# A change to a kernel

A Trainium2 kernel in Tile. Each change is traced through the code before it is run; then its result is given, and at the end why.

## The inputs

From the reference program:

~~~python
D_MODEL = 1024
BATCH = 1
SEQ = 512
DEPTH = 2
GRID_W = 64
CTX_LEN = 256
ROPE_THETA = 10000.0
EPS = 1e-6
Q_BLOCK = 128
MLA_HEADS = 4
MLA_Q_RANK = 256
MLA_KV_RANK = 128
MLA_NOPE = 64
MLA_ROPE = 32
MLA_V = 64
DIFF_HEADS = 4
DIFF_QK = 32
DIFF_V = 2 * DIFF_QK
GQA_HEADS = 8
GQA_KV_HEADS = 2
GQA_DIM = 64
GQA_GROUP = GQA_HEADS // GQA_KV_HEADS
MIX_WIDTH = MLA_HEADS * MLA_V + DIFF_HEADS * DIFF_V + GQA_HEADS * GQA_DIM
FFN_HIDDEN = -(-8 * D_MODEL // (3 * 256)) * 256
IN_SIZES = (
    MLA_Q_RANK,
    MLA_KV_RANK + MLA_ROPE,
    DIFF_HEADS * 2 * DIFF_QK,
    DIFF_HEADS * 2 * DIFF_QK,
    DIFF_HEADS * DIFF_V,
    GQA_HEADS * GQA_DIM,
    GQA_KV_HEADS * GQA_DIM,
    GQA_KV_HEADS * GQA_DIM,
)
IN_WIDTH = sum(IN_SIZES)
MLA_SCALE = 1.0 / math.sqrt(MLA_NOPE + MLA_ROPE)
DIFF_SCALE = 1.0 / math.sqrt(DIFF_QK)
GQA_SCALE = 1.0 / math.sqrt(GQA_DIM)
kernel_name = "hymba_style_mla_diff_gqa_dit_block"
_drawn_inputs = setup_inputs
def setup_inputs(seed: int = 0) -> dict:
    key = jax.random.key(seed)
    ks = iter(jax.random.split(key, 32))
    def nrm(shape, scale):
        return jax.random.normal(next(ks), shape, jnp.float32) * scale
    def gain(shape):
        return 1.0 + 0.05 * jax.random.normal(next(ks), shape, jnp.float32)
    D = D_MODEL
    return {
        "x": nrm((BATCH, SEQ, D), 1.0),
        "c": nrm((BATCH, D), 1.0),
        "ctx": nrm((BATCH, CTX_LEN, D), 1.0),
        "c_ctx": nrm((D,), 1.0),
        "w_ada": nrm((DEPTH, D, 6 * D), 0.5 * D ** -0.5),
        "b_ada": nrm((DEPTH, 6 * D), 0.01),
        "g_attn_pre": gain((DEPTH, D)),
        "g_attn_post": gain((DEPTH, D)),
        "w_in": nrm((DEPTH, D, IN_WIDTH), D ** -0.5),
        "g_mla_q": gain((DEPTH, MLA_Q_RANK)),
        "w_mla_qb": nrm((DEPTH, MLA_Q_RANK, MLA_HEADS * (MLA_NOPE + MLA_ROPE)), MLA_Q_RANK ** -0.5),
        "g_mla_kv": gain((DEPTH, MLA_KV_RANK)),
        "w_mla_kvb": nrm((DEPTH, MLA_KV_RANK, MLA_HEADS * (MLA_NOPE + MLA_V)), MLA_KV_RANK ** -0.5),
        "lambda_q1": nrm((DEPTH, DIFF_QK), 0.1),
        "lambda_k1": nrm((DEPTH, DIFF_QK), 0.1),
        "lambda_q2": nrm((DEPTH, DIFF_QK), 0.1),
        "lambda_k2": nrm((DEPTH, DIFF_QK), 0.1),
        "g_diff_sub": gain((DEPTH, DIFF_V)),
        "g_gqa_q": gain((DEPTH, GQA_DIM)),
        "g_gqa_k": gain((DEPTH, GQA_DIM)),
        "w_out": nrm((DEPTH, MIX_WIDTH, D), MIX_WIDTH ** -0.5),
        "g_ffn_pre": gain((DEPTH, D)),
        "g_ffn_post": gain((DEPTH, D)),
        "w_ffn_gate": nrm((DEPTH, D, FFN_HIDDEN), D ** -0.5),
        "w_ffn_up": nrm((DEPTH, D, FFN_HIDDEN), D ** -0.5),
        "w_ffn_down": nrm((DEPTH, FFN_HIDDEN, D), FFN_HIDDEN ** -0.5),
    }
def setup_inputs(seed=0):
    import zlib
    import numpy as np
    out = dict(_drawn_inputs(seed))
    spreads = {}
    factors = {'g_attn_pre': 3.248,
     'g_attn_post': 2.794,
     'g_mla_q': 8.0,
     'g_mla_kv': 7.177,
     'lambda_q1': 7.352,
     'lambda_k1': 8.0,
     'lambda_q2': 7.781,
     'lambda_k2': 6.442,
     'g_diff_sub': 3.172,
     'g_gqa_q': 8.0,
     'g_gqa_k': 8.0,
     'g_ffn_post': 2.901}
    for name, (base, spread) in spreads.items():
        noise = np.random.default_rng([zlib.crc32(name.encode()), seed]).standard_normal(out[name].shape)
        drawn = base * np.exp(spread * noise) if base else spread * noise
        out[name] = __import__('jax').numpy.asarray(drawn.astype(out[name].dtype))
    for name, factor in factors.items():
        out[name] = (out[name] * factor).astype(out[name].dtype)
    return out
~~~

## The kernel

This version passes the check below. Parts that the changes do not touch are left out, as marked.

~~~python
import math
from contextlib import ExitStack
import numpy as np
import concourse.bass as bass
import concourse.tile as tile
from concourse import mybir
from concourse._compat import with_exitstack
from concourse.masks import make_identity
F32 = mybir.dt.float32
F32R = mybir.dt.float32r
AF = mybir.ActivationFunctionType
ALU = mybir.AluOpType
AX = mybir.AxisListType
D = 1024
SEQ = 512
CTX = 256
DEPTH = 2
GRID_W = 64
EPS = 1e-6
FF = 2816
NH = FF // 128
NK = D // 128
NL = SEQ // 128
NT = NL + CTX // 128
T = SEQ + CTX
# ... lines 26 to 29 left out
C_DQ, C_DK, C_QM, N1W = 0, 256, 512, 896
C_GQ, C_GK, C_KN, N2W = 0, 512, 640, 896
Y_DIFF, Y_MLA, Y_GQA = 0, 512, 0
W_QA, W_KVA, W_DQ, W_DV, W_GQ, W_GK = 0, 256, 416, 928, 1184, 1696
def _body(nc, tc, es, I, out):
    def pool(name, bufs=1, **kw):
        return es.enter_context(tc.tile_pool(name=name, bufs=bufs, **kw))
    cst = pool("cst")
    stat = pool("stat", 10)
# ... lines 39 to 46 stand in the diff
    mm = nc.tensor.matmul
# ... lines 48 to 57 stand in the diff
    V.memset(mhalf, -0.5)
    sel = cst.tile([128, 2, 2], F32, name="sel")
    V.memset(sel, 0.0)
    V.memset(sel[:, 0, 0:1], 1.0)
    V.memset(sel[:, 1, 1:2], 1.0)
    ropeS = cst.tile([128, NL, 2, 16], F32, name="ropeS")
    ropeL = cst.tile([128, NL, 2, 32], F32, name="ropeL")
    sc = cst.tile([128, 2, NK], F32, name="sc")
    mod_d = [drp.tile([2, 6, D], F32, name=f"mod{l}") for l in range(DEPTH)]
    x_d = [drp.tile([T, D], F32, name=f"xd{i}") for i in range(3)]
    def x_src(stage, t):
        if stage == 0:
            return I["x"][0, t * 128:(t + 1) * 128, :] if t < NL else \
                I["ctx"][0, (t - NL) * 128:(t - NL + 1) * 128, :]
        return x_d[stage - 1][t * 128:(t + 1) * 128, :]
    def split_h(eng, out_h, src):
        if eng == "a":
            A.copy(out=out_h, in_=src)
        elif eng == "g":
            G.tensor_scalar(out=out_h, in0=src, scalar1=1.0, scalar2=0.0, op0=ALU.mult, op1=ALU.add)
        else:
            V.tensor_copy(out=out_h, in_=src)
    def split_l(out_l, src, h, eng="v"):
        e = V if eng == "v" else G
        e.tensor_tensor(out=out_l, in0=src, in1=h.bitcast(F32), op=ALU.subtract)
    def wunit(nk, n, parts, heng, leng="v", scale=None):
        st = ring.tile([128, 1024], F32, tag="st", name="st", bufs=2)
        stv = st[:, :nk * n].rearrange("p (k n) -> p k n", k=nk)
        for c0, c1, src in parts:
# ... lines 87 to 91 left out
        h = ring.tile([128, 1024], F32R, tag="wh", name="wh", bufs=4)
        lo = ring.tile([128, 1024], F32R, tag="wl", name="wl", bufs=4)
        split_h(heng, h[:, :nk * n], st[:, :nk * n])
        split_l(lo[:, :nk * n], st[:, :nk * n], h[:, :nk * n], leng)
        return (h[:, :nk * n].rearrange("p (k n) -> p k n", k=nk),
                lo[:, :nk * n].rearrange("p (k n) -> p k n", k=nk))
    def mm3(ps, a, b, start, stop):
        mm(ps, lhsT=a[0], rhs=b[0], start=start, stop=False)
        mm(ps, lhsT=a[0], rhs=b[1], start=False, stop=False)
        mm(ps, lhsT=a[1], rhs=b[0], start=False, stop=stop)
    def rms_inv(ss, n, width):
        v = stat.tile([128, 16], F32, tag="v", name="v")
        V.tensor_scalar(out=v[:, :n], in0=ss, scalar1=1.0 / width, scalar2=EPS, op0=ALU.mult, op1=ALU.add)
# ... lines 105 to 128 stand in the diff
        for s in range(nstr):
            mm(ps[:2, :], lhsT=sel[:, s, :], rhs=acc[s], start=(s == 0), stop=(s == nstr - 1))
        ada_post(l, v, c0, ps, rowt)
        yield
    def ada_post(l, v, c0, ps, rowt):
        g = {1: "g_attn_pre", 2: "g_attn_post", 4: "g_ffn_pre", 5: "g_ffn_post"}.get(v)
        for h in range(2):
            x0, x1 = c0 + h * 256, c0 + (h + 1) * 256
# ... lines 137 to 140 left out
            if g is not None:
                dma(out=gr, in_=I[g][l, x0:x1].partition_broadcast(2))
                if v in (1, 4):
                    V.scalar_tensor_tensor(out=row, in0=row, scalar=1.0, in1=gr, op0=ALU.add, op1=ALU.mult)
                else:
                    V.tensor_tensor(out=row, in0=row, in1=gr, op=ALU.mult)
            dma2(out=mod_d[l][:, v, x0:x1], in_=row)
    def load_mod(dst, l, s, v):
# ... lines 149 to 215 stand in the diff
        TQ = NQ * 128
        lam_init = 0.8 - 0.6 * math.exp(-0.3 * l)
        N1 = natp.tile([128, NT, N1W], F32, tag="nat", name="N1")
        N2 = natp.tile([128, NT, N2W], F32, tag="nat", name="N2")
        with ExitStack() as sa:
            att = sa.enter_context(tc.tile_pool(name=f"att{l}", bufs=1, reuse_waits="tile"))
            def a_qk(name, dt=F32R):
                return att.tile([128, T], dt, tag="qk", name=name, bufs=4)
            def a_P(name, dt=F32):
                return att.tile([128, T], dt, tag="P", name=name, bufs=5)
            def a_sm(name="sm"):
                return att.tile([128, 512], F32, tag="sm", name=name, bufs=2)
            def a_OT(name):
                return att.tile([128, T], F32, tag="OT", name=name, bufs=3)
            gd = att.tile([128, 64], F32, name="gd")
            ggq = att.tile([128, 64], F32, name="ggq")
            ggk = att.tile([128, 64], F32, name="ggk")
            gmq = att.tile([128, 2], F32, name="gmq")
            gmk = att.tile([128, 1], F32, name="gmk")
            lamt = a_OT("lamt")[:, :128].rearrange("p (i d) -> p i d", i=4)
            kpn = att.tile([128, NT, 32], F32, name="kpn")
# ... lines 237 to 254 left out
            Vg = att.tile([128, 6, 2, 2, 64], F32R, name="Vg")
            def rope(out4, src4, table, t, H, half, tmps):
                t1, t2 = (x[:, :H * 2 * half].rearrange("p (h a d) -> p h a d", h=H, a=2) for x in tmps)
                c = table[:, t, 0, :].unsqueeze(1).unsqueeze(1).to_broadcast([128, H, 2, half])
                s = table[:, t, 1, :].unsqueeze(1).to_broadcast([128, H, half])
                V.tensor_tensor(out=t1, in0=src4, in1=c, op=ALU.mult)
                V.tensor_tensor(out=t2[:, :, 0, :], in0=src4[:, :, 1, :], in1=s, op=ALU.mult)
                V.tensor_tensor(out=t2[:, :, 1, :], in0=src4[:, :, 0, :], in1=s, op=ALU.mult)
                G.tensor_tensor(out=out4[:, :, 0, :], in0=t1[:, :, 0, :], in1=t2[:, :, 0, :], op=ALU.subtract)
                G.tensor_tensor(out=out4[:, :, 1, :], in0=t1[:, :, 1, :], in1=t2[:, :, 1, :], op=ALU.add)
            def rot(ap, H):
                return ap.rearrange("p (h a d) -> p h a d", h=H, a=2)
            if l == 0:
                later = (x for v in (2, 3, 4) for c0 in (0, 512) for x in ada_mac(
# ... lines 269 to 425 stand in the diff
            LAT, CTXP = 0, 1
            def pieces(n):
                return [(0, n)] if n <= 4 else [(0, 3), (3, 6)]
            def prep(name, n, src, w, evac):
                items = []
                for a, b in pieces(n):
                    def f(a=a, b=b):
                        tr = ps_m(name)
                        for t in range(a, b):
                            nc.tensor.transpose(tr[:w, (t - a) * 128:(t - a + 1) * 128], src(t), ident)
                        evac(tr[:w, :(b - a) * 128], slice(a * 128, b * 128))
# ... lines 437 to 446 left out
                return ring.tile([128, 1024], F32R, tag="wh", name=name, bufs=4)
            def r_l(name):
                return ring.tile([128, 1024], F32R, tag="wl", name=name, bufs=4)
# ... lines 450 to 535 left out
                    def f(a=a, b=b):
                        tr = ps_m("trO")
                        for t in range(a, b):
                            nc.tensor.transpose(tr[:, (t - a) * 128:(t - a + 1) * 128], OT[:, t * 128:(t + 1) * 128],
                                                ident)
                        V.tensor_tensor(out=dst[:, a:b],
                                        in0=tr[:, :(b - a) * 128].rearrange("p (t j d) -> p t j d", t=b - a, j=2),
                                        in1=box["ri"][:, :, a:b].rearrange("p j t -> p t j").unsqueeze(3)
                                        .to_broadcast([128, b - a, 2, 64]), op=ALU.mult)
# ... lines 545 to 551 left out
                        ss = stat.tile([128, 16], F32, tag="ss", name="ss")
# ... lines 553 to 613 left out
                    ch, cl = (ring.tile([128, 1024], F32R, tag="st", name=x, bufs=2)[:, :512] for x in ("ch", "cl"))
# ... lines 615 to 690 left out
            while n < N or ready or due:
# ... lines 692 to 723 left out
                for _ in range(-(-len(side) // nl)):
                    side.pop(0)()
                if norms and not side:
                    norms.pop(0)()
                n += 1
# ... lines 729 to 754 stand in the diff
                for k in (2 * u, 2 * u + 1):
                    mm3(p, (yT[t][:, 0, k, :], yT[t][:, 1, k, :]), (w[0][:, k % 2, :], w[1][:, k % 2, :]),
                        k == 0, k == NK - 1)
            for u in range(4):
                w = w_o(u, 0)
                for t in range(NQ):
                    part(banks[t], t, u, w)
# ... lines 762 to 764 left out
            for t in range(NQ):
# ... lines 766 to 769 left out
                if t == 0:
                    gm, am, bm = md[:, 0], md[:, 1], md[:, 2]
                if t == NL:
                    gm, am, bm = md[:, 3], md[:, 4], md[:, 0]
                if t in (0, NL):
                    load_mod(gm, l, s, 2)
                    load_mod(am, l, s, 4)
                    load_mod(bm, l, s, 3)
# ... lines 778 to 783 stand in the diff
            fa = sf.enter_context(tc.tile_pool(name=f"fa{l}", bufs=8, reuse_waits="tile"))
            aT = []
            with ExitStack() as s1:
                f1 = s1.enter_context(tc.tile_pool(name=f"f1{l}", bufs=1, reuse_waits="tile"))
                def f1t(tag, bufs, w=512):
                    return lambda: f1.tile([128, w], F32, tag=tag, name=tag, bufs=bufs)
                later = iter(()) if last else (
# ... lines 791 to 793 left out
                for ch in range(NH // 2):
                    W = []
# ... lines 796 to 799 left out
                    for jj in range(2):
                        j = 2 * ch + jj
                        if j < 8:
                            a = fa.tile([128, T], F32, tag="a", name="a")
                        else:
                            q, r = divmod(j - 8, 7)
                            if r == 0:
# ... lines 807 to 813 stand in the diff
                        else:
                            groups = [[(0, 4)], [(4, 6)]] if j == 0 else [[(0, 4), (4, 6)]]
                        for grp in groups:
                            for gu in range(2):
                                for k in range(NK):
                                    wh, wl = W[gu][k // 4]
                                    w = [x[:, k % 4, jj * 128:(jj + 1) * 128] for x in (wh, wl)]
# ... lines 821 to 832 stand in the diff
                        next(later, None)
                        next(later, None)
                for _ in later:
                    pass
            with ExitStack() as s2:
                f2 = s2.enter_context(tc.tile_pool(name=f"f2{l}", bufs=1, reuse_waits="tile"))
                yh = f2.tile([128, NT, 512], F32, name="yh")
                md = [f2.tile([128, D], F32, name=f"md{i}") for i in range(3)]
                ss0 = stat.tile([128, 8], F32, tag="ss0", name="ss0", bufs=2)
                if not last:
                    hT = new_hT()
                half = NQ // 2
                for hf in range(2):
# ... lines 846 to 857 stand in the diff
                                                                              hf * 512:(hf + 1) * 512])], "a")
                            for kk in range(2):
                                k = 2 * u + kk
                                sps = []
                                for a in range(0, nb, half):
                                    sp = f2.tile([128, 2, T // 2], F32R, tag="sp", name="sp", bufs=4)
                                    w = half * 128
                                    src = aT[k][:, c0 + a * 128:c0 + a * 128 + w]
# ... lines 866 to 879 left out
                        for i, t in enumerate(ts_):
                            for x in ends:
                                prod(i, *x)
                            if hf == 0:
                                half0(acc[i], yh[:, t, :], ss0[:, t:t + 1])
                                continue
                            s = 0 if t < NL else 1
                            if t in (0, NL):
                                load_mod(md[0], l, s, 5)
                                if not last:
# ... lines 890 to 903 stand in the diff
        inv = (np.float32(10000.0) ** (-np.arange(quarter, dtype=np.float32) / np.float32(quarter))).astype(np.float32)
        t = np.arange(SEQ)
        row, col = (t // GRID_W).astype(np.float32), (t % GRID_W).astype(np.float32)
        ang = np.concatenate([row[:, None] * inv, col[:, None] * inv], axis=-1).astype(np.float32)
        cs = np.stack([np.cos(ang), np.sin(ang)], axis=1).astype(np.float32)
        return np.ascontiguousarray(cs.reshape(NL, 128, 2, rot // 2).transpose(1, 0, 2, 3))
# ... lines 910 to 934 left out
~~~

## The check

Each version is built for the chip and then run in the instruction-level simulator with its race detector on. The run must end, and the outputs must be finite and agree with the reference within bounds. A version can fail by a data race, a semaphore race, a deadlock, NaN or inf, wrong values, a read of memory that it has not written, or a refusal by the build. The simulator fills memory that was never written with NaN and refuses most reads of bytes that still belong to an earlier tile. Tile gives a tile its slot at its first write; tiles of one tag take their slots in the order in which the code first writes them, while other ready work may be reordered; a deadlock over slots is found when the kernel is built.

## Change 1, to the kernel above

~~~diff
--- before.py
+++ after.py
@@ -39,8 +39,6 @@
     ring = pool("ring")
     natp = pool("natp", 2)
     arp = pool("arp", 1)
-    psp = pool("psp", 2, space=bass.MemoryType.PSUM)
-    pmp = pool("pmp", 4, space=bass.MemoryType.PSUM)
     drp = pool("drp", 1, space=bass.MemoryType.DRAM)
     dma = nc.sync.dma_start
     dma2 = nc.gpsimd.dma_start
@@ -48,10 +46,17 @@
     V = nc.vector
     A = nc.scalar
     G = nc.gpsimd
+    psum = {}
+    def psum_scope(stack, name, singles, doubles=0):
+        e = stack.enter_context(tc.tile_pool(name=name, bufs=1, reuse_waits="tile", space=bass.MemoryType.PSUM))
+        psum["m"] = lambda n: e.tile([128, 512], F32, tag="m", name=n, bufs=singles)
+        psum["s"] = lambda n: e.tile([128, 1024], F32, tag="s", name=n, bufs=doubles)
     def ps_s(name):
-        return psp.tile([128, 1024], F32, tag="s", name=name)
+        return psum["s"](name)
     def ps_m(name):
-        return pmp.tile([128, 512], F32, tag="m", name=name)
+        return psum["m"](name)
+    gst = ExitStack()
+    psum_scope(gst, "psg0", 8)
     ident = cst.tile([128, 128], F32, name="ident")
     make_identity(nc, ident)
     mhalf = cst.tile([128, 16], F32, name="mhalf")
@@ -105,24 +110,21 @@
         r = stat.tile([128, 16], F32, tag="r", name="r")
         G.tensor_tensor(out=r[:, :n], in0=v[:, :n], in1=mhalf[:, :n], op=ALU.pow)
         return r
-    def ada_native(l, v, c0, rowt, stt):
-        ps = ps_m(f"ada{l}{v}")
-        for k in range(NK):
-            st = stt()
-            dma(out=st, in_=I["w_ada"][l, k * 128:(k + 1) * 128, v * D + c0:v * D + c0 + 512])
-            mm(ps[:2, :], lhsT=sc[:, :, k], rhs=st, start=(k == 0), stop=(k == NK - 1))
-        ada_post(l, v, c0, ps, rowt)
+    def w_ada(l, v, c0, k):
+        return I["w_ada"][l, k * 128:(k + 1) * 128, v * D + c0:v * D + c0 + 512]
+    def mac(acc, st, k):
+        for s, a in enumerate(acc):
+            c = sc[:, s, k:k + 1]
+            if k == 0:
+                V.tensor_scalar(out=a, in0=st, scalar1=c, scalar2=None, op0=ALU.mult)
+            else:
+                V.scalar_tensor_tensor(out=a, in0=st, scalar=c, in1=a, op0=ALU.mult, op1=ALU.add)
     def ada_mac(l, v, c0, nstr, rowt, stt, acct):
         acc = [acct() for _ in range(nstr)]
         for k in range(NK):
             st = stt()
-            dma(out=st, in_=I["w_ada"][l, k * 128:(k + 1) * 128, v * D + c0:v * D + c0 + 512])
-            for s in range(nstr):
-                c = sc[:, s, k:k + 1]
-                if k == 0:
-                    V.tensor_scalar(out=acc[s], in0=st, scalar1=c, scalar2=None, op0=ALU.mult)
-                else:
-                    V.scalar_tensor_tensor(out=acc[s], in0=st, scalar=c, in1=acc[s], op0=ALU.mult, op1=ALU.add)
+            dma(out=st, in_=w_ada(l, v, c0, k))
+            mac(acc, st, k)
             if k in (2, 5):
                 yield
         ps = ps_m("adr")
@@ -149,67 +151,108 @@
         dma(out=dst, in_=mod_d[l][s, v, :].partition_broadcast(128))
     def new_hT():
         return arp.tile([128, 2, NT, NK, 128], F32R, tag="ar", name="hT")
-    def make_hT(hT, t, xt, tmp, a_mod, b_mod):
+    def row_inv(parts, junk):
         ss = stat.tile([128, 16], F32, tag="ss", name="ss")
-        A.activation(out=tmp, in_=xt, func=AF.Square, accum_out=ss[:, 0:1])
-        r = rms_inv(ss[:, 0:1], 1, D)
-        V.scalar_tensor_tensor(out=tmp, in0=xt, scalar=r[:, 0:1], in1=a_mod, op0=ALU.mult, op1=ALU.mult)
-        V.tensor_tensor(out=tmp, in0=tmp, in1=b_mod, op=ALU.add)
-        tr = ps_s("trx")
-        for k in range(NK):
-            nc.tensor.transpose(tr[:, k * 128:(k + 1) * 128], tmp[:, k * 128:(k + 1) * 128], ident)
-        trv = tr.rearrange("p (k n) -> p k n", k=NK)
-        split_h("a", hT[:, 0, t], trv)
-        split_l(hT[:, 1, t], trv, hT[:, 0, t])
+        for i, x in enumerate(parts):
+            A.activation(out=junk[i], in_=x, func=AF.Square, scale=1.0 / 32, accum_out=ss[:, i:i + 1])
+        return mean_inv(ss[:, 0:1], ss[:, 1:2] if len(parts) > 1 else None)
+    def mean_inv(a, b=None):
+        v = stat.tile([128, 16], F32, tag="v", name="v")
+        if b is None:
+            V.tensor_scalar(out=v[:, 0:1], in0=a, scalar1=EPS, scalar2=None, op0=ALU.add)
+        else:
+            V.tensor_scalar(out=v[:, 0:1], in0=a, scalar1=b, scalar2=EPS, op0=ALU.add, op1=ALU.add)
+        r = stat.tile([128, 16], F32, tag="r", name="r")
+        G.tensor_tensor(out=r[:, 0:1], in0=v[:, 0:1], in1=mhalf[:, 0:1], op=ALU.pow)
+        return r
+    def make_hT(hT, t, xs, tmp, a_mod, b_mod, r=None):
+        halves = [slice(0, 512), slice(512, 1024)]
+        if r is None:
+            r = row_inv(xs, [tmp[:, c] for c in halves])
+        for x, c in zip(xs, halves):
+            V.scalar_tensor_tensor(out=tmp[:, c], in0=x, scalar=r[:, 0:1], in1=a_mod[:, c], op0=ALU.mult, op1=ALU.mult)
+            G.tensor_tensor(out=tmp[:, c], in0=tmp[:, c], in1=b_mod[:, c], op=ALU.add)
+        for i in range(2):
+            tr = ps_m("trx")
+            for k in range(4):
+                nc.tensor.transpose(tr[:, k * 128:(k + 1) * 128], tmp[:, (4 * i + k) * 128:(4 * i + k + 1) * 128], ident)
+            trv = tr.rearrange("p (k n) -> p k n", k=4)
+            ks = slice(4 * i, 4 * i + 4)
+            split_h("a", hT[:, 0, t, ks], trv)
+            split_l(hT[:, 1, t, ks], trv, hT[:, 0, t, ks])
     def half0(ps, yh0, ss):
         A.copy(out=yh0, in_=ps)
-        A.activation(out=ps, in_=ps, func=AF.Square, accum_out=ss)
-    def residual(t, ps, yh0, ss0, g_mod, stage, dst, xt, nx):
+        A.activation(out=ps, in_=ps, func=AF.Square, scale=1.0 / 32, accum_out=ss)
+    def residual(t, ps, yh0, ss0, g_mod, stage, dst, xt, nx, fast=False):
         dma(out=xt, in_=x_src(stage, t))
         ss = stat.tile([128, 16], F32, tag="ss", name="ss")
-        A.activation(out=nx[:, 512:1024], in_=ps, func=AF.Square, accum_out=ss[:, 0:1])
-        V.tensor_tensor(out=ss[:, 1:2], in0=ss[:, 0:1], in1=ss0, op=ALU.add)
-        r = rms_inv(ss[:, 1:2], 1, D)
-        V.scalar_tensor_tensor(out=nx[:, 512:1024], in0=ps, scalar=r[:, 0:1], in1=g_mod[:, 512:1024],
-                               op0=ALU.mult, op1=ALU.mult)
-        V.scalar_tensor_tensor(out=nx[:, 0:512], in0=yh0, scalar=r[:, 0:1], in1=g_mod[:, 0:512],
-                               op0=ALU.mult, op1=ALU.mult)
-        G.tensor_tensor(out=nx, in0=nx, in1=xt, op=ALU.add)
-        if dst is not None:
-            dma2(out=dst, in_=nx)
+        A.activation(out=nx[1], in_=ps, func=AF.Square, scale=1.0 / 32, accum_out=ss[:, 0:1])
+        r = mean_inv(ss[:, 0:1], ss0)
+        for i, y in ((1, ps), (0, yh0)):
+            c = slice(512 * i, 512 * (i + 1))
+            V.scalar_tensor_tensor(out=nx[i], in0=y, scalar=r[:, 0:1], in1=g_mod[:, c], op0=ALU.mult, op1=ALU.mult)
+            e = V if fast else G
+            e.tensor_tensor(out=nx[i], in0=nx[i], in1=xt[:, c], op=ALU.add)
+            if dst is not None:
+                dma2(out=dst[:, c], in_=nx[i])
     with ExitStack() as s0:
         e0 = s0.enter_context(tc.tile_pool(name="e0", bufs=1, reuse_waits="tile"))
+        ones = e0.tile([128, 128], F32, name="ones")
+        V.memset(ones, 1.0)
+        selr = e0.tile([2, 2, 128], F32, name="selr")
+        for i in range(2):
+            V.tensor_copy(out=selr[:, i, :], in_=ident[0:2, i:i + 1].to_broadcast([2, 128]))
         crow = e0.tile([16, 128], F32, name="crow")
         dma(out=crow[0:8], in_=I["c"][0].rearrange("(k p) -> k p", p=128))
         dma(out=crow[8:16], in_=I["c_ctx"].rearrange("(k p) -> k p", p=128))
         psc = ps_m("psc")
         nc.tensor.transpose(psc[:, 0:16], crow, ident[:16, :16])
         A.activation(out=sc.rearrange("p s k -> p (s k)"), in_=psc[:, 0:16], func=AF.Silu)
-        def rowt():
-            return e0.tile([128, 768], F32, tag="row", name="row", bufs=4)
-        def stt():
-            return e0.tile([128, 512], F32, tag="st0", name="st0", bufs=6)
-        mac = (x for c0 in (0, 512) for x in ada_mac(0, 1, c0, 2, rowt, stt, lambda: e0.tile(
-            [128, 512], F32, tag="acc0", name="acc0", bufs=2)))
+        def bc(name, src):
+            t = e0.tile([128, D], F32, name=name)
+            dma(out=t, in_=src.partition_broadcast(128))
+            return t
+        am, bm = ([e0.tile([128, D], F32, name=f"mod_{n}{s}") for s in range(2)] for n in "ab")
+        xts, rinv = {}, {}
+        def load_x(t):
+            xts[t] = e0.tile([128, D], F32, tag="x", name="xt", bufs=3)
+            dma(out=xts[t], in_=x_src(0, t))
         for c0 in (0, 512):
-            next(mac)
-            ada_native(0, 0, c0, rowt, stt)
-            next(mac)
-            next(mac)
+            acc = [e0.tile([128, 512], F32, tag="acc0", name="acc0", bufs=3) for _ in range(2)]
+            ps = ps_m("ada")
+            for k in range(NK):
+                for v in (1, 0):
+                    st = e0.tile([128, 512], F32, tag="st0", name="st0", bufs=5)
+                    dma(out=st, in_=w_ada(0, v, c0, k))
+                    if v:
+                        mac(acc, st, k)
+                    else:
+                        mm(ps[:2, :], lhsT=sc[:, :, k], rhs=st, start=(k == 0), stop=(k == NK - 1))
+            if c0 == 0:
+                gb, b1, b0 = bc("gb", I["g_attn_pre"][0]), bc("b1", I["b_ada"][0, D:2 * D]), bc("b0", I["b_ada"][0, 0:D])
+                V.tensor_scalar(out=b1, in0=b1, scalar1=1.0, scalar2=None, op0=ALU.add)
+                load_x(0)
+            c = slice(c0, c0 + 512)
+            row = e0.tile([2, 512], F32, tag="row", name="row", bufs=2)
+            A.copy(out=row, in_=ps[:2, :])
+            for s in range(2):
+                pa = ps_m("adb")
+                mm(pa, lhsT=ones, rhs=acc[s], start=True, stop=True)
+                V.tensor_tensor(out=am[s][:, c], in0=pa, in1=b1[:, c], op=ALU.add)
+                G.tensor_tensor(out=am[s][:, c], in0=am[s][:, c], in1=gb[:, c], op=ALU.mult)
+                pb = ps_m("adb")
+                mm(pb, lhsT=selr[:, s, :], rhs=row, start=True, stop=True)
+                V.tensor_tensor(out=bm[s][:, c], in0=pb, in1=b0[:, c], op=ALU.add)
         dma(out=ropeS, in_=I["rope_s"])
         dma(out=ropeL, in_=I["rope_l"])
         hT = new_hT()
-        for s in range(2):
-            am = e0.tile([128, D], F32, name=f"am{s}", tag="am", bufs=2)
-            bm = e0.tile([128, D], F32, name=f"bm{s}", tag="bm", bufs=2)
-            for t in (range(NL) if s == 0 else range(NL, NT)):
-                xt = e0.tile([128, D], F32, tag="x", name="xt", bufs=3)
-                dma(out=xt, in_=x_src(0, t))
-                if t in (0, NL):
-                    load_mod(am, 0, s, 1)
-                    load_mod(bm, 0, s, 0)
-                tmp = e0.tile([128, D], F32, tag="xtmp", name="xtmp", bufs=2)
-                make_hT(hT, t, xt, tmp, am, bm)
+        for t in range(NT):
+            if t:
+                load_x(t)
+            tmp = e0.tile([128, D], F32, tag="xtmp", name="xtmp", bufs=2)
+            s = 0 if t < NL else 1
+            xs = [xts[t][:, 0:512], xts[t][:, 512:1024]]
+            make_hT(hT, t, xs, tmp, am[s], bm[s])
     for l in range(DEPTH):
         last = l == DEPTH - 1
         NQ = NL if last else NT
@@ -269,157 +312,157 @@
                     0, v, c0, 2, lambda: a_P("row"), lambda: a_qk("ast", F32)[:, :512], a_sm))
             else:
                 later = iter(())
-            def gemm_chunk(parts_of, n, toks, cols_of, evac, side=True, outer=False):
-                def step(ws, u, t, p, c0, c1):
-                    wh, wl = ws[u]
-                    for k in (2 * u, 2 * u + 1):
-                        mm3(p, (hT[:, 0, t, k, :], hT[:, 1, t, k, :]), (wh[:, k % 2, c0:c1], wl[:, k % 2, c0:c1]),
-                            k == 0, k == NK - 1)
-                def done(t, p):
-                    raw = a_OT("raw")[:, :n]
-                    A.copy(out=raw[:, :p.shape[1]], in_=p)
-                    evac(t, raw)
-                    if side:
-                        next(later, None)
-                def bank(i, t, box={}):
-                    c0, c1 = cols_of(t)
-                    if i >= 4:
-                        return ps_m("pin")[:, :c1 - c0], c0, c1
-                    if i % 2 == 0:
-                        box[0] = ps_s("pin")
-                    return box[0][:, i % 2 * 512:i % 2 * 512 + c1 - c0], c0, c1
-                ws = []
-                if outer:
-                    ws = [wunit(2, n, parts_of(u), "a", "g") for u in range(4)]
-                    for t in toks:
-                        c0, c1 = cols_of(t)
-                        p = ps_m("pin")[:, :c1 - c0]
-                        for u in range(4):
-                            step(ws, u, t, p, c0, c1)
-                        done(t, p)
-                    return
-                for u in range(4):
-                    ws.append(wunit(2, n, parts_of(u), "a", "g"))
-                    for i, t in enumerate(toks):
-                        if u == 0:
-                            if i == 0:
-                                banks = []
-                            banks.append(bank(i, t))
-                        step(ws, u, t, *banks[i])
-                        if u == 3:
-                            done(t, banks[i][0])
+            toks = list(range(NT))
             def w_cols(u, c0, c1):
                 return I["w_in"][l, u * 256:(u + 1) * 256, c0:c1]
-            toks = list(range(NT))
+            def rms_rope(x, H, g, t):
+                sq = a_P("rr")[:, 0:H * 64]
+                A.activation(out=sq, in_=x, func=AF.Square)
+                ss = stat.tile([128, 16], F32, tag="ss", name="ss")
+                hd = lambda y: y.rearrange("p (h d) -> p h d", h=H)
+                V.tensor_reduce(out=ss[:, :H], in_=hd(sq), axis=AX.X, op=ALU.add)
+                r = rms_inv(ss[:, :H], H, 64)
+                V.tensor_tensor(out=hd(x), in0=hd(x), in1=r[:, :H].unsqueeze(2).to_broadcast([128, H, 64]), op=ALU.mult)
+                G.tensor_tensor(out=hd(x), in0=hd(x), in1=g.unsqueeze(1).to_broadcast([128, H, 64]), op=ALU.mult)
+                if t < NL:
+                    rope(rot(x, H), rot(x, H), ropeL, t, H, 32, (a_P("rr1"), a_P("rr2")))
+            def evac_gq(t, p):
+                x = N2[:, t, C_GQ:C_GQ + 512]
+                A.copy(out=x, in_=p)
+                rms_rope(x, 8, ggq, t)
+            def evac_v(t, p):
+                pd = p[:, 0:256].rearrange("p (h d) -> p h d", h=4)
+                pg = p[:, 384:512].rearrange("p (h d) -> p h d", h=2)
+                vt, gt = Vd[t // 2][:, t % 2], Vg[:, t]
+                x = N2[:, t, C_GK:C_GK + 128]
+                A.copy(out=x, in_=p[:, 256:384])
+                split_h("a", vt[:, :, 0, :], pd)
+                split_h("a", gt[:, :, 0, :], pg)
+                split_l(vt[:, :, 1, :], pd, vt[:, :, 0, :])
+                split_l(gt[:, :, 1, :], pg, gt[:, :, 0, :])
+                rms_rope(x, 2, ggk, t)
             def evac_a(t, p):
                 ctx_k = last and t >= NL
-                o = 0 if not ctx_k else -160
-                junk = a_P("junk")
+                o = 0 if ctx_k else 160
+                x, y, z = N1[:, t, C_QM:C_QM + 256], N2[:, t, C_KN:C_KN + 128], kpn[:, t, :]
                 ss = stat.tile([128, 16], F32, tag="ss", name="ss")
                 v = stat.tile([128, 16], F32, tag="v", name="v")
                 r = stat.tile([128, 16], F32, tag="r", name="r")
-                A.activation(out=junk[:, 0:128], in_=p[:, 256 + o:384 + o], func=AF.Square, accum_out=ss[:, 1:2])
+                A.copy(out=y, in_=p[:, 0:128])
+                A.copy(out=z, in_=p[:, 128:160])
+                if not ctx_k:
+                    A.copy(out=x, in_=p[:, 160:416])
+                junk = a_P("junk")
+                A.activation(out=junk[:, 0:128], in_=y, func=AF.Square, accum_out=ss[:, 1:2])
                 V.tensor_scalar(out=v[:, 1:2], in0=ss[:, 1:2], scalar1=1.0 / 128, scalar2=EPS,
                                 op0=ALU.mult, op1=ALU.add)
-                lo = 1
                 if not ctx_k:
-                    A.activation(out=junk[:, 128:384], in_=p[:, 0:256], func=AF.Square, accum_out=ss[:, 0:1])
+                    A.activation(out=junk[:, 128:384], in_=x, func=AF.Square, accum_out=ss[:, 0:1])
                     V.tensor_scalar(out=v[:, 0:1], in0=ss[:, 0:1], scalar1=1.0 / 256, scalar2=EPS,
                                     op0=ALU.mult, op1=ALU.add)
-                    lo = 0
+                lo = 1 if ctx_k else 0
                 G.tensor_tensor(out=r[:, lo:2], in0=v[:, lo:2], in1=mhalf[:, lo:2], op=ALU.pow)
                 if not ctx_k:
-                    A.activation(out=N1[:, t, C_QM:C_QM + 256], in_=p[:, 0:256], func=AF.Copy, scale=r[:, 0:1])
-                V.tensor_scalar(out=N2[:, t, C_KN:C_KN + 128], in0=p[:, 256 + o:384 + o], scalar1=r[:, 1:2],
-                                scalar2=None, op0=ALU.mult)
-                pe = p[:, 384 + o:416 + o]
+                    V.tensor_scalar(out=x, in0=x, scalar1=r[:, 0:1], scalar2=None, op0=ALU.mult)
+                V.tensor_scalar(out=y, in0=y, scalar1=r[:, 1:2], scalar2=None, op0=ALU.mult)
                 if t < NL:
-                    rope(rot(kpn[:, t, :], 1), rot(pe, 1), ropeS, t, 1, 16,
-                         (junk[:, 384:416], junk[:, 416:448]))
-                else:
-                    V.tensor_copy(out=kpn[:, t, :], in_=pe)
-            gemm_chunk(lambda u: [(0, 416, w_cols(u, W_QA, W_QA + 416))], 416, toks,
-                       lambda t: (160, 416) if last and t >= NL else (0, 416), evac_a, side=False, outer=True)
-            wq = wunit(2, 384, [(0, 384, I["w_mla_qb"][l])], "a", "g", gmq)
-            wkv = wunit(1, 512, [(0, 512, I["w_mla_kvb"][l])], "a", "g", gmk)
-            def transposed(cols, nt, h_out, l_out, src, scale=None):
-                w = cols[1] - cols[0]
-                tr = ps_s("trq")
-                for t in range(nt):
-                    nc.tensor.transpose(tr[:w, t * 128:(t + 1) * 128], src[:, t, cols[0]:cols[1]], ident)
-                split_h("a", h_out[:w, :nt * 128], tr[:w, :nt * 128])
-                split_l(l_out[:w, :nt * 128], tr[:w, :nt * 128], h_out[:w, :nt * 128])
-            qaT = [(a_qk("qaTh"), a_qk("qaTl")) for _ in range(2)]
-            for k in range(2):
-                transposed((C_QM + k * 128, C_QM + (k + 1) * 128), NQ, qaT[k][0], qaT[k][1], N1)
-            ckT = (a_P("ckTh", F32R), a_P("ckTl", F32R))
-            transposed((C_KN, C_KN + 128), NT, ckT[0], ckT[1], N2)
-            for t in range(NQ):
-                p = ps_m("pqm")[:, :384]
+                    rope(rot(z, 1), rot(z, 1), ropeS, t, 1, 16, (junk[:, 384:416], junk[:, 416:448]))
+            def evac_dqk(t, p):
+                if last and t >= NL:
+                    A.copy(out=N1[:, t, C_DK:C_DK + 256], in_=p)
+                    return
+                x = N1[:, t, C_DQ:C_DQ + 512]
+                A.copy(out=x, in_=p)
+                if t < NL:
+                    rope(rot(x, 16), rot(x, 16), ropeS, t, 16, 16, (a_P("ropa"), a_P("ropb")))
+            def mla_proj(wq, wkv):
+                def transposed(src, c0, nt, hl):
+                    for a in range(0, nt, 3):
+                        b = min(a + 3, nt)
+                        tr = ps_m("trq")
+                        for t in range(a, b):
+                            nc.tensor.transpose(tr[:, (t - a) * 128:(t - a + 1) * 128], src[:, t, c0:c0 + 128], ident)
+                        c = slice(a * 128, b * 128)
+                        split_h("a", hl[0][:, c], tr[:, :(b - a) * 128])
+                        split_l(hl[1][:, c], tr[:, :(b - a) * 128], hl[0][:, c])
+                qaT = [(a_qk("qaTh"), a_qk("qaTl")) for _ in range(2)]
+                ckT = (a_P("ckTh", F32R), a_P("ckTl", F32R))
+                transposed(N2, C_KN, NT, ckT)
                 for k in range(2):
-                    mm3(p, [x[:, t * 128:(t + 1) * 128] for x in qaT[k]], [x[:, k, :] for x in wq], k == 0, k == 1)
-                pv = p.rearrange("p (h d) -> p h d", h=4)
-                qv = N1[:, t, C_QM:C_QM + 384].rearrange("p (h d) -> p h d", h=4)
-                if t < NL:
-                    A.copy(out=qv[:, :, 0:64], in_=pv[:, :, 0:64])
-                    tm = a_OT("ropt")
-                    rope(qv[:, :, 64:96].rearrange("p h (a d) -> p h a d", a=2),
-                         pv[:, :, 64:96].rearrange("p h (a d) -> p h a d", a=2), ropeS, t, 4, 16,
-                         (tm[:, 0:128], tm[:, 128:256]))
-                else:
-                    A.copy(out=qv, in_=pv)
-            for t in range(NT):
-                p = ps_m("pkv")
-                mm3(p, [x[:, t * 128:(t + 1) * 128] for x in ckT], [x[:, 0, :] for x in wkv], True, True)
-                pv = p.rearrange("p (h d) -> p h d", h=4)
-                A.copy(out=N2[:, t, C_KN:C_KN + 256].rearrange("p (h d) -> p h d", h=4), in_=pv[:, :, 0:64])
-                vt = Vm[t // 2][:, t % 2]
-                A.copy(out=vt[:, :, 0, :], in_=pv[:, :, 64:128])
-                split_l(vt[:, :, 1, :], pv[:, :, 64:128], vt[:, :, 0, :])
-            def evac_dqk(t, p):
-                if t < NL:
-                    tm1, tm2 = a_P("ropa"), a_P("ropb")
-                    rope(rot(N1[:, t, C_DQ:C_DQ + 512], 16), rot(p, 16), ropeS, t, 16, 16, (tm1, tm2))
-                elif last:
-                    V.tensor_copy(out=N1[:, t, C_DK:C_DK + 256], in_=p[:, :256])
-                else:
-                    V.tensor_copy(out=N1[:, t, C_DQ:C_DQ + 512], in_=p)
-            gemm_chunk(lambda u: [(0, 512, w_cols(u, W_DQ, W_DQ + 512))], 512, toks,
-                       lambda t: (256, 512) if last and t >= NL else (0, 512), evac_dqk)
-            def rms_rope(dst, p, H, g, t):
-                n = H * 64
-                tm = a_P("rr")
-                sq = tm[:, 0:n]
-                A.activation(out=sq, in_=p, func=AF.Square)
-                ss = stat.tile([128, 16], F32, tag="ss", name="ss")
-                hd = lambda x: x.rearrange("p (h d) -> p h d", h=H)
-                V.tensor_reduce(out=ss[:, :H], in_=hd(sq), axis=AX.X, op=ALU.add)
-                r = rms_inv(ss[:, :H], H, 64)
-                V.tensor_tensor(out=hd(sq), in0=hd(p), in1=r[:, :H].unsqueeze(2).to_broadcast([128, H, 64]),
-                                op=ALU.mult)
-                gb = g.unsqueeze(1).to_broadcast([128, H, 64])
-                if t < NL:
-                    G.tensor_tensor(out=hd(sq), in0=hd(sq), in1=gb, op=ALU.mult)
-                    rope(rot(dst, H), rot(sq, H), ropeL, t, H, 32, (a_P("rr1"), a_P("rr2")))
-                else:
-                    G.tensor_tensor(out=hd(dst), in0=hd(sq), in1=gb, op=ALU.mult)
-            def evac_v(t, p):
-                pd = p[:, 0:256].rearrange("p (h d) -> p h d", h=4)
-                vt = Vd[t // 2][:, t % 2]
-                split_h("v", vt[:, :, 0, :], pd)
-                split_l(vt[:, :, 1, :], pd, vt[:, :, 0, :], "g")
-                pg = p[:, 384:512].rearrange("p (h d) -> p h d", h=2)
-                split_h("v", Vg[:, t, :, 0, :], pg)
-                split_l(Vg[:, t, :, 1, :], pg, Vg[:, t, :, 0, :], "g")
-                rms_rope(N2[:, t, C_GK:C_GK + 128], p[:, 256:384], 2, ggk, t)
-            gemm_chunk(lambda u: [(0, 256, w_cols(u, W_DV, W_DV + 256)), (256, 512, w_cols(u, W_GK, W_GK + 256))],
-                       512, toks, lambda t: (0, 512), evac_v)
-            def evac_gq(t, p):
-                rms_rope(N2[:, t, C_GQ:C_GQ + 512], p, 8, ggq, t)
-            gemm_chunk(lambda u: [(0, 512, w_cols(u, W_GQ, W_GQ + 512))], 512, toks[:NQ],
-                       lambda t: (0, 512), evac_gq)
+                    transposed(N1, C_QM + k * 128, NQ, qaT[k])
+                for t in range(NT):
+                    p = ps_m("pkv")
+                    q = slice(t * 128, (t + 1) * 128)
+                    mm3(p, [x[:, q] for x in ckT], [x[:, 0, :] for x in wkv], True, True)
+                    pv = p.rearrange("p (h d) -> p h d", h=4)
+                    A.copy(out=N2[:, t, C_KN:C_KN + 256].rearrange("p (h d) -> p h d", h=4), in_=pv[:, :, 0:64])
+                    vt = Vm[t // 2][:, t % 2]
+                    split_h("a", vt[:, :, 0, :], pv[:, :, 64:128])
+                    split_l(vt[:, :, 1, :], pv[:, :, 64:128], vt[:, :, 0, :])
+                    if t >= NQ:
+                        continue
+                    p = ps_m("pqm")[:, :384]
+                    for k in range(2):
+                        mm3(p, [x[:, q] for x in qaT[k]], [x[:, k, :] for x in wq], k == 0, k == 1)
+                    x = N1[:, t, C_QM:C_QM + 384]
+                    A.copy(out=x, in_=p)
+                    if t < NL:
+                        pe = x.rearrange("p (h d) -> p h d", h=4)[:, :, 64:96].rearrange("p h (a d) -> p h a d", a=2)
+                        tm = a_P("ropt")
+                        rope(pe, pe, ropeS, t, 4, 16, (tm[:, 0:128], tm[:, 128:256]))
+            chunks = [
+                (512, lambda u: [(0, 512, w_cols(u, W_GQ, W_GQ + 512))], toks[:NQ], None, evac_gq),
+                (512, lambda u: [(0, 256, w_cols(u, W_DV, W_DV + 256)), (256, 512, w_cols(u, W_GK, W_GK + 256))],
+                 toks, None, evac_v),
+                (416, lambda u: [(0, 160, w_cols(u, W_KVA, W_KVA + 160)), (160, 416, w_cols(u, W_QA, W_QA + 256))],
+                 toks, (0, 160), evac_a),
+                (512, lambda u: [(0, 512, w_cols(u, W_DQ, W_DQ + 512))], toks, (256, 512), evac_dqk),
+            ]
+            loads = [lambda c=c, u=u: wunit(2, c[0], c[1](u), "a", "g") for c in chunks for u in range(4)]
+            loads[14:14] = [lambda: wunit(2, 384, [(0, 384, I["w_mla_qb"][l])], "a", "g", gmq),
+                            lambda: wunit(1, 512, [(0, 512, I["w_mla_kvb"][l])], "a", "g", gmk)]
+            ws = [f() for f in loads[:4]]
+            loads = loads[4:]
+            def used():
+                if loads:
+                    ws.append(loads.pop(0)())
+            def step(w, u, t, p, c0, c1):
+                for k in (2 * u, 2 * u + 1):
+                    mm3(p, (hT[:, 0, t, k, :], hT[:, 1, t, k, :]), (w[0][:, k % 2, c0:c1], w[1][:, k % 2, c0:c1]),
+                        k == 0, k == NK - 1)
+            for ci, (n, _, ts_, ctx_cols, evac) in enumerate(chunks):
+                cols = [ctx_cols if last and t >= NL and ctx_cols else (0, n) for t in ts_]
+                if ci == 0:
+                    for i, t in enumerate(ts_):
+                        p = ps_m("pin")[:, :n]
+                        for u in range(4):
+                            step(ws[u], u, t, p, 0, n)
+                            if i == len(ts_) - 1:
+                                used()
+                        evac(t, p)
+                    ws = ws[4:]
+                    continue
+                banks = []
+                for u in range(4):
+                    if ci == 3 and u == 2:
+                        wq, wkv = ws.pop(0), ws.pop(0)
+                        mla_proj(wq, wkv)
+                        used()
+                        used()
+                    w = ws.pop(0)
+                    for i, (t, (c0, c1)) in enumerate(zip(ts_, cols)):
+                        if u == 0:
+                            banks.append(ps_m("pin")[:, :c1 - c0])
+                        step(w, u, t, banks[i], c0, c1)
+                        if u == 3:
+                            evac(t, banks[i])
+                        if i % 2:
+                            next(later, None)
+                    used()
             for _ in later:
                 pass
+            gst.close()
+            psum_scope(sa, f"psa{l}", 4, 2)
             ar = arp.tile([128, 12, 1024], F32R, tag="ar", name="PT").rearrange("p a b -> p (a b)")
             PT = ar[:, 0:9216].rearrange("p (s i k q) -> p s i k q", s=3, i=2, k=6)
             EX = ar[:, 9216:12288].rearrange("p (s q) -> p s q", s=4)
@@ -729,26 +772,28 @@
             for f in side + norms:
                 f()
         with ExitStack() as so:
+            gst = ExitStack()
+            psum_scope(gst, f"psg{l + 1}", 8)
             op = so.enter_context(tc.tile_pool(name=f"op{l}", bufs=1, reuse_waits="tile"))
             yT = []
             srcs = [(N1, Y_MLA), (N1, Y_MLA + 128), (N1, Y_DIFF), (N1, Y_DIFF + 128)] + \
                 [(N2, Y_GQA + 128 * i) for i in range(4)]
             for t in range(NQ):
-                tr = ps_s("try")
-                for k, (n, c) in enumerate(srcs):
-                    nc.tensor.transpose(tr[:, k * 128:(k + 1) * 128], n[:, t, c:c + 128], ident)
                 y = op.tile([128, 2, NK, 128], F32R, tag="yT", name="yT", bufs=6)
-                trv = tr.rearrange("p (k n) -> p k n", k=NK)
-                split_h("a", y[:, 0], trv)
-                split_l(y[:, 1], trv, y[:, 0])
+                for i in range(2):
+                    tr = ps_m("try")
+                    for k, (n, c) in enumerate(srcs[4 * i:4 * i + 4]):
+                        nc.tensor.transpose(tr[:, k * 128:(k + 1) * 128], n[:, t, c:c + 128], ident)
+                    trv = tr.rearrange("p (k n) -> p k n", k=4)
+                    ks = slice(4 * i, 4 * i + 4)
+                    split_h("a", y[:, 0, ks], trv)
+                    split_l(y[:, 1, ks], trv, y[:, 0, ks])
                 yT.append(y)
             yh = natp.tile([128, NT, 512], F32, tag="nat", name="yh")
             md = natp.tile([128, 5, D], F32, tag="nat", name="md")
             ss0 = stat.tile([128, 8], F32, tag="ss0", name="ss0", bufs=2)
             hT = new_hT()
-            banks = [ps_s("po") for _ in range(2)]
-            banks = [x[:, i * 512:(i + 1) * 512] for x in banks for i in range(2)] + \
-                [ps_m("po") for _ in range(NQ - 4)]
+            banks = [ps_m("po") for _ in range(NQ)]
             def w_o(u, hf):
                 return wunit(2, 512, [(0, 512, I["w_out"][l, u * 256:(u + 1) * 256, hf * 512:(hf + 1) * 512])], "a", "g")
             def part(p, t, u, w):
@@ -778,6 +823,7 @@
                 xt = op.tile([128, D], F32, tag="x", name="xt", bufs=4)
                 nx = op.tile([128, D], F32, tag="x", name="nx", bufs=4)
                 st = 2 * l
+                nx = [nx[:, 0:512], nx[:, 512:1024]]
                 residual(t, p, yh[:, t, :], ss0[:, t:t + 1], gm, st, x_d[st][t * 128:(t + 1) * 128, :], xt, nx)
                 make_hT(hT, t, nx, xt, am, bm)
         with ExitStack() as sf:
@@ -807,7 +853,7 @@
                                 an = natp.tile([128, 7, T], F32, tag="nat", name="an")
                             a = an[:, r, :]
                         aT.append(a)
-                        ps = ps_s("gu")
+                        ps = [ps_m("gu") for _ in range(2)]
                         pc = ps_m("guc") if not last else None
                         if last:
                             groups = [[(0, 2)], [(2, 4)]] if j == 0 else [[(0, 4)]]
@@ -821,12 +867,12 @@
                                     for i, (wi, hi) in enumerate(((0, 0), (0, 1), (1, 0))):
                                         for a0, a1 in grp:
                                             o = pc[:, gu * 256:(gu + 1) * 256] if a0 == NL else \
-                                                ps[:, gu * 512 + a0 * 128:gu * 512 + a1 * 128]
+                                                ps[gu][:, a0 * 128:a1 * 128]
                                             mm(o, lhsT=w[wi], rhs=hT[:, hi, a0:a1, k, :], start=(k == 0 and i == 0),
                                                stop=(k == NK - 1 and i == 2))
                         tmp = f1.tile([128, T], F32, tag="silu", name="silu", bufs=2)
-                        A.activation(out=tmp[:, :512], in_=ps[:, 0:512], func=AF.Silu)
-                        V.tensor_tensor(out=a[:, :512], in0=tmp[:, :512], in1=ps[:, 512:1024], op=ALU.mult)
+                        A.activation(out=tmp[:, :512], in_=ps[0], func=AF.Silu)
+                        V.tensor_tensor(out=a[:, :512], in0=tmp[:, :512], in1=ps[1], op=ALU.mult)
                         if not last:
                             A.activation(out=tmp[:, 512:768], in_=pc[:, 0:256], func=AF.Silu)
                             V.tensor_tensor(out=a[:, 512:768], in0=tmp[:, 512:768], in1=pc[:, 256:512], op=ALU.mult)
@@ -846,12 +892,7 @@
                     passes = [list(range(NQ))] if hf == 0 else [list(range(half)), list(range(half, NQ))]
                     for ts_ in passes:
                         nb = len(ts_)
-                        acc = []
-                        for i in range(0, min(nb - 1, 4), 2):
-                            s_ = ps_s("acc")
-                            acc += [s_[:, 0:512], s_[:, 512:1024]]
-                        while len(acc) < nb:
-                            acc.append(ps_m("acc"))
+                        acc = [ps_m("acc") for _ in range(nb)]
                         c0 = ts_[0] * 128
                         def operands(u):
                             wh, wl = wunit(2, 512, [(0, 512, I["w_ffn_down"][l, u * 256:(u + 1) * 256,
@@ -890,14 +931,19 @@
                                     load_mod(md[1], l + 1, s, 1)
                                     load_mod(md[2], l + 1, s, 0)
                             xt = f2.tile([128, D], F32, tag="x", name="xt", bufs=3)
-                            nx = f2.tile([128, D], F32, tag="x", name="nx", bufs=3)
+                            if ts_[0]:
+                                nx = [fa.tile([128, T], F32, tag="a", name="nx")[:, :512] for _ in range(2)]
+                            else:
+                                nx = f2.tile([128, D], F32, tag="x", name="nx", bufs=3)
+                                nx = [nx[:, 0:512], nx[:, 512:1024]]
                             if last:
                                 dst = out[0, t * 128:(t + 1) * 128, :]
                             else:
                                 dst = x_d[1][t * 128:(t + 1) * 128, :] if t < NL else None
-                            residual(t, acc[i], yh[:, t, :], ss0[:, t:t + 1], md[0], 2 * l + 1, dst, xt, nx)
+                            residual(t, acc[i], yh[:, t, :], ss0[:, t:t + 1], md[0], 2 * l + 1, dst, xt, nx, last)
                             if not last:
                                 make_hT(hT, t, nx, xt, md[1], md[2])
+    gst.close()
 def _rope_consts():
     def table(rot):
         quarter = rot // 4
~~~

### Trace

1. Hunks in order.
 - Pools: `psp`/`pmp` (2×2 + 4 banks) become `psum_scope` pools, tag "m" (1 bank) and tag "s" (2 banks). `gst` opens `psg0` with 8 singles.
 - `ada_native` is removed; `w_ada` and `mac` are added.
 - `make_hT`, `half0` and `residual` work by 512-column halves, with `scale=1.0 / 32`.
 - `e0`: layer 0's shift and scale are built on chip (`ones`, `selr`, `am`, `bm`).
 - Projections: four `chunks`, an 18-entry `loads` list, evacuations through SBUF, and `mla_proj` inside chunk 3. Then `gst.close()` and a `psa` scope.
 - Output: `try` by halves, `banks` as singles, a new `psg`. FFN: `gu` becomes two singles. Down: `acc` as singles; `nx` from `fa` tag "a" in second passes.

2. Do the PSUM scopes fit? `psg` holds 8 singles, 8 banks. `psa` has `singles=4, doubles=2`: 4 + 4 = 8. `gst.close()` runs before `psum_scope(sa, ...)`; `sa` ends before `psum_scope(gst, f"psg{l + 1}", 8)`. So two scopes are never open together, and the last `gst.close()` follows the loop. `gst` closes while the SBUF pool `att` is open, but that pool is in another memory. In the changed lines `ps_s` is not called under `psg`, where `doubles=0`; the remaining uses would sit in left-out attention lines, under `psa`.

3. `e0` arithmetic. Is `am` right? `mac` leaves in `acc[s]` the sum over k of `st*sc`, per partition; `mm(pa, lhsT=ones, rhs=acc[s])` sums the 128 partitions into every row. Then `b1` (raised by 1) is added and `gb` multiplied: (1 + scale)·g, as `ada_post` forms for v = 1. For `bm`, `selr[:, i, :]` copies `ident[0:2, i:i+1]`, so row j of selector i is 1 only at j = i; K = 2 picks row s of `row`. `row` is written by `A.copy` from `ps[:2, :]` first. All G operands here are SBUF, and each V add has at most one PSUM input. The Trainium skill's PSUM page bars GpSimd from PSUM; nothing here breaks that.

4. Layer 0's v = 0, 1 no longer reach `mod_d[0]`. Is there a reader? The printed layer-l loads use v = 2, 4, 3, 5; v = 1, 0 are read only from `l + 1`. The unwritten rows have no printed reader.

5. `e0` slots and space. `acc0` has 3 slots: c0 = 0 takes two, c0 = 512 takes the third and one released after its `mm(pa)`. Bytes: 512 + 1024 + 512 + 12288 (gb, b1, b0) + 16384 (am, bm) + 12288 (x) + 6144 + 10240 + 4096 + 8192 = 71680. Beside it stand arp 49152, ring 40960, natp 43008, cst 2208 and printed stat tags about 1984: 208992 of about 212,800. The gap is under 5 KiB, so a comparison helps: the unchanged FFN-down phase holds `fa` 8·3072 = 24576 plus yh 12288, md 12288, x 12288 and sp 12288, total 73728, beside the same pools. 71680 is smaller, so this fits.

6. Norms. `scale=1.0 / 32` gives x²/1024 per element, so the accumulator is the mean over D = 1024. `half0` scales alike, and `mean_inv(ss[:, 0:1], ss0)` adds both halves and EPS. `make_hT` sums two accumulators in the same way. Its junk is `tmp`, in the callers `xt`, which `residual` has finished reading; Tile orders that reuse. `b_mod` and `tmp` are SBUF, legal for G.

7. Weight queue by hand. `loads` has 16 units, with wq and wkv inserted at index 14: 12, 13 are chunk 3's u = 0, 1; 14 is wq, 15 wkv; 16, 17 are u = 2, 3. Four are loaded; in chunk 0, on the last token, `used()` follows each `step(ws[u], ...)`, so the new unit takes a slot whose readers are already written; `ws = ws[4:]` keeps units 4 to 7. Chunks 1 and 2 pop one and load one. Chunk 3: pop 12, load 16; pop 13, load 17; u = 2 pops 14 and 15 for `mla_proj`, then 16; u = 3 pops 17. At most four units live in `bufs=4`. Later `used()` calls find an empty list.

8. Can PSUM stall? Chunk 3 holds 6 "pin" banks while `mla_proj` cycles `trq`, `pkv`, `pqm` through the other 2. Each is evacuated on the page before a third is needed, and none depends on the held six. `adr` in `later` is taken and consumed inside one `next`, and its 18 yields end within the 24 calls of chunks 1 and 2. Output: 6 `po`, 2 left. FFN: 3 per j plus `adr`. Down: 6, then 3 with `trx`. No cycle forms.

9. Columns. The KVA/QA chunk puts 0..128 latent, 128..160 rope key, 160..416 query; `evac_a` reads those, and last-layer context computes only (0, 160). N1: diff 0..512, `C_QM` 512..896. N2: GQ 0..512, GK 512..640, KN 640..896. `mla_proj` runs all its transposes before `pkv`/`pqm` overwrite their sources, and `evac_a` has normalised them in chunk 2. Diff context in the last layer takes (256, 512) into `C_DK`.

10. In-place rope: three V products go to t1, t2 before G writes `out4`, and Tile orders the overlap. G's former `split_l(..., "g")` on raw SBUF is now the default V on PSUM, as it must be. `rms_rope` gets `x` in N2. Tags: qk needs 4 of 4 for `qaT`, with `later` exhausted; P holds ckT's 2 plus `ropt`, of 5.

11. `fa` reuse for `nx`. Does it wait on tiles still needed? `if ts_[0]` is true only for the second pass of hf = 1, which is the last reader of `aT`. The reads `src = aT[k][...]` are written in the u loop, before the token loop with `prod(i, *x)`. So slots free first: 6 tiles at l = 0, 4 at l = 1, of 8. Lines between are partly left out.

12. FFN: `ps[gu]` is a bank of its own; in the last layer's j = 0 the (0, 2) group finishes before (2, 4) starts in that bank. The Trainium skill's PSUM page says `first_mm` clears bits, not data, so the finished sums survive.

13. No fault was found. The riskiest new accesses are the two free banks under `mla_proj` while six accumulations stay open, closed by each `split_h`/`split_l` or `A.copy` pair straight after its matmuls, and the PSUM scope handover, closed by `gst.close()` before `psum_scope(sa, f"psa{l}", 4, 2)`. What remains is the left-out lines and the builder's treatment of pools closed out of nesting order. The forecast is that it passes.

Verdict before the run: it passes the check (chance of passing: 77 in 100).

### Result

The version passed the check.

## Why change 1 passed

A near version deadlocked:

~~~text
DeadlockException: Deadlock detected!
Tile b0_112 (needed by I-190, InstTensorTensor from kernel.py::245) is waiting for a slot of tag 'b0' (without tag= or offset=, a tile's tag is its name) of pool 'e0' (bufs=1); all of that tag's slots are held by b0_177.
Tile xtmp_332 (needed by I-334, InstActivation from kernel.py::157) is waiting for a slot of tag 'xtmp' (without tag= or offset=, a tile's tag is its name) of pool 'e0' (bufs=2); all of that tag's slots are held by xtmp_276, xtmp_304.
Tile xt_414 (needed by I-415, InstDMACopy from kernel.py::219) is waiting for a slot of tag 'x' of pool 'e0' (bufs=3); all of that tag's slots are held by xt_330, xt_358, xt_386.
[cut]
~~~

From that version to this one:

~~~diff
--- before.py
+++ after.py
@@ -213,5 +213,5 @@
             dma(out=t, in_=src.partition_broadcast(128))
             return t
-        am, bm = ([e0.tile([128, D], F32, name=f"{n}{s}") for s in range(2)] for n in "ab")
+        am, bm = ([e0.tile([128, D], F32, name=f"mod_{n}{s}") for s in range(2)] for n in "ab")
         xts, rinv = {}, {}
         def load_x(t):
@@ -409,5 +409,5 @@
                     if t < NL:
                         pe = x.rearrange("p (h d) -> p h d", h=4)[:, :, 64:96].rearrange("p h (a d) -> p h a d", a=2)
-                        tm = a_OT("ropt")
+                        tm = a_P("ropt")
                         rope(pe, pe, ropeS, t, 4, 16, (tm[:, 0:128], tm[:, 128:256]))
             chunks = [
~~~

The easiest place to break was tag sharing in pool `e0`. `bc("b1", ...)` and `bc("b0", ...)` allocate with `name=name`, no `tag=` and `bufs=1`, so the name is the tag, as the message states. In this version `am, bm` are named `f"mod_{n}{s}"`, giving `mod_a0` to `mod_b1`, so the bias rows and the modulation tiles have separate slots.

In the near version `f"{n}{s}"` gave `bm` the names `b0` and `b1`, the same tags as the bias rows. A slot goes to the tile first written. The bias DMA is written before `V.tensor_tensor(out=bm[s][:, c], in0=pb, in1=b0[:, c], op=ALU.add)`, so the bias row took it: `b0_177`. The tile `b0_112`, needed by the InstTensorTensor I-190, is `bm[0]`, since of the two tiles with that tag only `bm[0]` is written by such an instruction. That instruction reads the row whose slot its output needs, and the row is read again at `c0 = 512`, so it can never be released first. The `xtmp` and `x` waits very likely follow: `make_hT` needs `bm`. The `b1` pair shares a tag too, but the cut message does not show it.

The deciding rule, one slot per tag with the name as default tag, comes from the message and the code's `bufs=1`. The deadlock is found at build, so no program reaches a chip.

The trace in hindsight. The pass was reached without checking the decisive point. Step 5 adds 12288 (gb, b1, b0) and 16384 (am, bm) as separate allocations, which is correct here, but it never compares their names; with the near names two slots would have been shared. No step looks at default tags in `e0`.

Step 6 is false in "Its junk is `tmp`, in the callers `xt`": two calls pass `xt`, but the one in `e0` passes `tmp`, the `xtmp` tile.

The byte total 208992 with the printed stat tags, the 18 yields against 24 calls and the unit order 12 to 17 recount correctly. Step 2 raised, and step 13 left open, how the builder treats pools closed out of nesting order; the pass settles that for this build. Steps 2, 4 and 11 rest partly on left-out lines.

To carry over. To carry over, when a change adds tiles without `tag=`, `offset=` or a `bufs=` of their own to a `bufs=1` pool, expand every formatted name and compare it with the other names in that pool: two live tiles with one name share one slot, and an instruction that reads one to write the other cannot start.
